# A change to a kernel

A Trainium2 kernel in raw Bass. Each change is traced through the code before it is run; then its result is given, and at the end why.

## The inputs

From the reference program:

~~~python
D_MODEL = 1024
BATCH = 1
SEQ = 1024
DEPTH = 1
HEAD_DIM = 64
GDN_HEADS = 6
GDN_DIM = GDN_HEADS * HEAD_DIM
GDN_CONV = 4
GDN_CHUNK = 64
NSA_HEADS = 6
NSA_KV_HEADS = 2
NSA_GROUP = NSA_HEADS // NSA_KV_HEADS
NSA_DIM = NSA_HEADS * HEAD_DIM
NSA_KV_DIM = NSA_KV_HEADS * HEAD_DIM
CMP_STRIDE = 16
CMP_LEN = 2 * CMP_STRIDE
SEL_BLOCK = 64
SEL_TOPK = 8
WINDOW = 512
Q_BLOCK = 128
CONV_CH = 256
CONV_WIDTH = 31
MIX_DIM = GDN_DIM + NSA_DIM + CONV_CH
D_FF = 2816
FFN_CONV = 3
ROPE_THETA = 10000.0
EPS = 1e-6
NEG = -1e30
FORCE = 1e4
SPLIT_SIZES = (GDN_DIM, GDN_DIM, GDN_DIM, GDN_DIM, GDN_HEADS, GDN_HEADS,
               NSA_DIM, NSA_KV_DIM, NSA_KV_DIM, NSA_KV_DIM, NSA_KV_DIM, NSA_KV_DIM, NSA_KV_DIM,
               3 * NSA_HEADS, 2 * CONV_CH)
IN_DIM = sum(SPLIT_SIZES)
kernel_name = "hybrid_gdn_nsa_conformer_block"
_drawn_inputs = setup_inputs
def setup_inputs(seed: int = 0) -> dict:
    key = jax.random.key(seed)
    ks = jax.random.split(key, 26)
    f32 = jnp.float32
    nrm = lambda k, shape, sc: jax.random.normal(k, shape, f32) * sc
    gain = lambda k, n: 1.0 + 0.05 * jax.random.normal(k, (DEPTH, n), f32)
    dt = jnp.exp(jax.random.uniform(ks[10], (DEPTH, GDN_HEADS), f32, math.log(1e-3), math.log(1e-1)))
    return {
        "x": jax.random.normal(ks[0], (BATCH, SEQ, D_MODEL), f32),
        "positions": (jnp.arange(SEQ, dtype=jnp.int32)[None, :]
                      + jax.random.randint(ks[1], (BATCH, 1), 0, SEQ, dtype=jnp.int32)),
        "norm_mix_pre": gain(ks[2], D_MODEL),
        "norm_mix_post": gain(ks[3], D_MODEL),
        "norm_ffn_pre": gain(ks[4], D_MODEL),
        "norm_ffn_post": gain(ks[5], D_MODEL),
        "w_in": nrm(ks[6], (DEPTH, D_MODEL, IN_DIM), D_MODEL ** -0.5),
        "w_out": nrm(ks[7], (DEPTH, MIX_DIM, D_MODEL), MIX_DIM ** -0.5),
        "gdn_conv_w": nrm(ks[8], (DEPTH, GDN_CONV, 3 * GDN_DIM), GDN_CONV ** -0.5),
        "gdn_a_log": jnp.log(jax.random.uniform(ks[9], (DEPTH, GDN_HEADS), f32, 1.0, 16.0)),
        "gdn_dt_bias": dt + jnp.log(-jnp.expm1(-dt)),
        "gdn_norm_g": gain(ks[11], HEAD_DIM),
        "nsa_cmp_wk": nrm(ks[12], (DEPTH, CMP_LEN, HEAD_DIM, HEAD_DIM), (CMP_LEN * HEAD_DIM) ** -0.5),
        "nsa_cmp_wv": nrm(ks[13], (DEPTH, CMP_LEN, HEAD_DIM, HEAD_DIM), (CMP_LEN * HEAD_DIM) ** -0.5),
        "nsa_cmp_pe_k": nrm(ks[14], (DEPTH, CMP_LEN, HEAD_DIM), 0.02),
        "nsa_cmp_pe_v": nrm(ks[15], (DEPTH, CMP_LEN, HEAD_DIM), 0.02),
        "cc_dw_w": nrm(ks[16], (DEPTH, CONV_WIDTH, CONV_CH), CONV_WIDTH ** -0.5),
        "cc_dw_b": nrm(ks[17], (DEPTH, CONV_CH), 0.02),
        "cc_ln_g": gain(ks[18], CONV_CH),
        "cc_ln_b": nrm(ks[19], (DEPTH, CONV_CH), 0.02),
        "ffn_w_up": nrm(ks[20], (DEPTH, D_MODEL, 2 * D_FF), D_MODEL ** -0.5),
        "ffn_conv_w": nrm(ks[21], (DEPTH, FFN_CONV, 2 * D_FF), FFN_CONV ** -0.5),
        "ffn_w_down": nrm(ks[22], (DEPTH, D_FF, D_MODEL), D_FF ** -0.5),
    }
def setup_inputs(seed=0):
    import zlib
    import numpy as np
    out = dict(_drawn_inputs(seed))
    spreads = {}
    factors = {'nsa_cmp_pe_k': 22.322, 'nsa_cmp_pe_v': 4.584, 'cc_dw_b': 3.027, 'cc_ln_b': 5.28}
    for name, (base, spread) in spreads.items():
        noise = np.random.default_rng([zlib.crc32(name.encode()), seed]).standard_normal(out[name].shape)
        drawn = base * np.exp(spread * noise) if base else spread * noise
        out[name] = __import__('jax').numpy.asarray(drawn.astype(out[name].dtype))
    for name, factor in factors.items():
        out[name] = (out[name] * factor).astype(out[name].dtype)
    return out
~~~

## The kernel

This version passes the check below. Parts that the changes do not touch are left out, as marked.

~~~python
import math
from contextlib import ExitStack
import numpy as np
import concourse.bass as bass
from concourse import mybir
F32 = mybir.dt.float32
BF16 = mybir.dt.bfloat16
I32 = mybir.dt.int32
F32R = mybir.dt.float32r
ACT = mybir.ActivationFunctionType
ALU = mybir.AluOpType
AX = mybir.AxisListType
P = 128
S = 1024
D = 1024
NT = S // P
KD = D // P
# ... lines 18 to 62 left out
    def view(self, at, shape, dtype=F32):
        words = int(np.prod(shape)) // (2 if dtype == BF16 else 1)
        v = self.arena[:, at:at + words]
        if dtype != F32:
            v = v.bitcast(dtype)
        if len(shape) > 1:
            names = " ".join(f"d{i}" for i in range(len(shape)))
            v = v.rearrange(f"p ({names}) -> p {names}", **{f"d{i}": n for i, n in enumerate(shape)})
        return v
# ... lines 72 to 78 left out
        self.sem, self.n = sem, 0
# ... lines 80 to 85 left out
SPLIT_W = 1.0 / 64
def inv_freq():
    return (1.0 / (np.float32(THETA) ** (np.arange(0, HD, 2, dtype=np.float32) / np.float32(HD)))).astype(np.float32)
PC_GMIX, PC_GFFN, PC_GCONV, PC_CCW, PC_CCB, PC_LNG, PC_LNB, PC_GNG = 0, 8, 16, 52, 114, 116, 118, 120
# ... lines 90 to 92 left out
def gdn_prepare(t):
    steps = [("A1a", t), ("A1r", t), ("A1s", t), ("A1n", t), ("A1b", t), ("A2a", t), ("A2b", t), ("A3a", t), ("A3b", t)]
    for l in range(LEVELS):
        steps.append(("M", t, l))
        if 1 <= l < LEVELS - 1:
            steps.append(("X", t, l))
        steps.append(("XT", t, l))
    return steps + [("A4", t)]
def gdn_scan(t):
    return [(s, t, c) for c in range(2) for s in ("B1", "B3", "C1", "B2")] + [("C1r", t), ("C1s", t), ("C1n", t), ("C2", t)]
# ... lines 103 to 110 left out
def nsa_scores():
    steps = []
    for t, kind, kv in GROUPS:
        if kind == 1 and kv == 0:
            steps += [("Nq", t, 0), ("Nq", t, 1), ("Nc1", t)]
# ... lines 116 to 120 left out
def nsa_ranks(t):
    return [("Nc1b", t)] + [("Nr", t, kv, part) for kv in range(KV) for part in range(RANK_PARTS) if chosen(t)]
def nsa_blocks(name):
    return [[(name, t, kind, kv, b) for b in range(*key_blocks(t, kind))] for t, kind, kv in GROUPS]
def ring(sizes, ends):
    at, places, after = 0, [], []
# ... lines 127 to 133 left out
        places.append(at)
        after.append(old[-1] if old else None)
        at += n
# ... lines 137 to 143 stand in the diff
    "r": sum(map(nsa_ranks, range(NT)), []),
    "t": sum(nsa_blocks("NT"), []),
# ... lines 146 to 165 stand in the diff
assert not any(list(left) for left in _next.values())
HT = NT // 2
CLASSIC = 3
RING = 5
UP_KINDS = "ccsssssssssssssssss"
SEVEN = [j for j in range(CLASSIC, NF) if UP_KINDS[j - CLASSIC] == "s"]
A1, A2, B1, B2 = "a1", "a2", "b1", "b2"
def up_order():
    order = []
    for j in range(CLASSIC, NF):
        if j in SEVEN:
            own = [(i, j) for i in (1, 5, 6, 2, 7, 4, 3)]
        else:
            own = [(i, j) for i in (A1, A2, B1, B2)]
# ... lines 180 to 183 left out
MULTS = up_order()
PRODUCTS = len(MULTS)
# ... lines 186 to 217 left out
LATE = {
# ... lines 219 to 230 left out
    "wo_hi": ("w_hi", 28),
# ... lines 232 to 246 left out
    "dn_hi": ("w_hi", 36 + 2 * CLASSIC + PRODUCTS),
# ... lines 248 to 251 left out
    "wo_lv": ("conv_done", 9),
    "wo_used": ("b_dm", 16),
    "up_c1": ("rot_mul", 16),
    "up_conv": ("up_conv", 0),
    "f_y": ("cc_ag", 8),
    "wo_lo": ("w_lo", 28),
    "x1": ("h_lo", 8),
    "v_lo": ("rot", 32),
    "up_lo": ("w_lo", 33),
    "up_prod": ("ident_ready", 2),
    "dn_lo": ("w_lo", 33 + 2 * CLASSIC + PRODUCTS),
    "fin": ("h_lo", 16),
    "wo_st0": ("w_st0", 160),
    "wo_st1": ("w_st1", 112),
    "xr_in0": ("x_in0", 32),
    "xr_in1": ("x_in1", 32),
    "xr_in2": ("gmix_in", 16),
    "up_st0": ("x_in2", 32),
    "up_st1": ("x_in3", 32),
    "up_st2": ("w_gate", 192),
    "dn_st0": ("w_st0", 224),
    "dn_st1": ("w_st1", 176),
    "dn_st2": ("w_st2", 112),
    "dn_st3": ("w_st3", 64),
    "x1r0": ("x_in0", 80),
    "x1r1": ("x_in1", 80),
    "x1r2": ("gpost_in", 32),
    "x1r3": ("gp_in", 32),
    "sw_st0": ("vcbd_in", 32),
# ... lines 281 to 290 left out
def build(nc, a, out, scratch, qkv_mid, act_mid):
    ctx = ExitStack()
    with ctx:
        sem_names = {}
        def sem(name):
            if name not in sem_names:
                sem_names[name] = ctx.enter_context(nc.semaphore(name))
            return sem_names[name]
        def late(name, value=0):
            early, base = LATE[name]
            return sem(early), base + value
        arena_at = -(-nc.sbuf_base // 32) * 32
        arena = ctx.enter_context(nc.sbuf_tensor("arena", [P, 53200], F32))
        R = Regions(arena)
# ... lines 305 to 312 left out
        h_p = rounded("h_p", 0, [KD, S])
        h_q = rounded("h_q", 8192, [KD, S])
# ... lines 315 to 502 left out
        cmpe = mix2([NSLC, NSLC])
        assert m2[0] <= 48224
        wo_at = [8192, 10240, 26624, 14336, 16384, 18432, 12288, 24576]
# ... lines 506 to 511 stand in the diff
        gpost_mix = R.view(32768, [D])
        gffn = R.view(33792, [D])
        h2_p = rounded("h2_p", 34816, [2, KD, S // 2])
        h2_q = rounded("h2_q", 43008, [2, KD, S // 2])
# ... lines 516 to 521 left out
        up_st = [R.view(w, [KD, P]) for w in up_at]
        up_p = [rounded(f"up_p{c}", w + 1024, [KD, P]) for c, w in enumerate(up_at)]
        up_q = [rounded(f"up_q{c}", w + 2048, [KD, P]) for c, w in enumerate(up_at)]
        y_up = [R.view(18432 + 1024 * c, [S]) for c in range(2)]
        dn_slot = (0, 1, 3, 2)
        dn_st = [R.view(slot_at[c], [D]) for c in dn_slot]
        dn_p = [rounded(f"dn_p{c}", slot_at[c] + 1024, [D]) for c in dn_slot]
        dn_q = [rounded(f"dn_q{c}", slot_at[c] + 2048, [D]) for c in dn_slot]
# ... lines 530 to 532 left out
        gpost_ffn = R.view(40960, [D])
        y_dn = R.view(43008, [NT, D])
        x1r = lambda t: y_dn[:, (t + HT) % NT]
        junk2 = R.view(41984, [D])
# ... lines 537 to 550 left out
        sw = [R.view(w, [2, KD, P]) for w in (28672, 20480)]
# ... lines 552 to 595 left out
        def conf_spread(act):
# ... lines 597 to 599 left out
            act.activation(lnr, lnr, ACT.Exp, scale=-0.5).then_inc(sem("cc_rs"), 1)
# ... lines 601 to 606 left out
        nsa_nt = [s for s in MIX if s[0] == "NT"]
# ... lines 608 to 615 left out
        def nt_turned(eng, step):
            _, turned, _, u = nt_at(step)
            eng.wait_ge(turned, u + 1)
# ... lines 619 to 642 left out
        def mixer_loads(sp):
            sp.wait_ge(sem("rot"), 4 * NT)
            sp.wait_ge(sem("w_lo"), 26)
            compress_load(sp, "nsa_cmp_wk", wck, "wck_in")
            sp.wait_ge(*late("qkv_st", 16 * 9))
            sp.wait_ge(sem("w_lo"), len(PIECES))
# ... lines 649 to 730 left out
        def mixer_pool(pool):
            def I1():
# ... lines 733 to 737 left out
                pool.tensor_tensor(o[:, 0, :], c_[:, 0, :], s_[:, 1, :], ALU.subtract).then_inc(sem("kc_rot"), 1)
# ... lines 739 to 741 left out
            def A1b(t):
# ... lines 743 to 752 left out
            def B1(t, c):
# ... lines 754 to 758 left out
            def A3a(t):
# ... lines 760 to 764 left out
            def XT(t, l):
# ... lines 766 to 770 left out
            def Nc1(t):
# ... lines 772 to 775 left out
            def add(t, n):
                if n == 0:
                    pool.wait_ge(sem("n_ot"), t + 1)
                else:
                    pool.wait_ge(sem("n_pt"), pt_use(("Nb", t, 0)) + 1)
                pool.tensor_tensor(oacc, oacc, otmp, ALU.add).then_inc(sem("n_acc"), 1)
            def Nc3(t):
                add(t, 0)
# ... lines 784 to 796 stand in the diff
            else:
                eng.wait_ge(*late("wo_lo", len([x for x in range(c + 1) if x not in WO_DVE])))
        def run(steps):
            for step in MIX:
                if step[0] in steps:
                    steps[step[0]](*step[1:])
        def mixer_act(act):
            flat = lambda x: x.rearrange("p h d -> p (h d)")
            def I0():
# ... lines 806 to 812 left out
            def I2():
                act.wait_ge(sem("kc_rot"), 2)
                act.activation(kct[:, 0], ck, ACT.Copy, scale=SPLIT_W)\
                    .then_inc(late("kc_hi")[0], 1)
            def I3():
                act.wait_ge(sem("kcT_mm"), 1)
                act.activation(kcs.rearrange("p k c -> p (k c)"), psum[:, 2, 256:256 + KV * CH], ACT.Copy).then_inc(sem("kcT_out"), 1)
            def I4():
                act.wait_ge(sem("vc_mm"), 1)
                act.wait_ge(sem("kc_zero"), 2)
                for kv, rows in enumerate(ck_rows):
                    vc = psum[rows, 3, HD:2 * HD]
                    for p in range(kv, kv + 2):
                        act.activation(vcbd[rows, p, HD * kv:HD * kv + HD], vc, ACT.Copy).then_inc(sem("vc_out"), 1)
                    act.activation(cv[rows], vc, ACT.Copy).then_inc(sem("vc_out"), 1)
            def A1a(t):
# ... lines 829 to 831 left out
            def A1s(t):
# ... lines 833 to 835 left out
                act.activation(rs, rs, ACT.Exp, scale=-0.5).then_inc(sem("g_rs"), 1)
            def A1b(t):
                act.wait_ge(sem("g_v"), t + 1)
                act.activation(flat(vt), psum[:, 0, 0:GDIM], ACT.Copy).then_inc(sem("g_vt"), 1)
            def A2a(t):
                act.wait_ge(sem("g_t1"), t + 1)
                act.activation(kTn, psum[:, 1, 0:GDIM].rearrange("p (h c) -> p h c", h=3), ACT.Copy).then_inc(sem("g_kT"), 1)
            def A2b(t):
                act.wait_ge(sem("g_t2"), 2 * t + 2)
                act.activation(flat(qT), psum[:, 1, 0:GDIM], ACT.Copy).then_inc(sem("g_qT"), 1)
            def A3a(t):
                act.wait_ge(sem("g_D"), t + 1)
                act.activation(flat(DTc), psum[:, 0, 0:GDIM], ACT.Exp).then_inc(sem("g_DT"), 1)
            def A4(t):
                act.wait_ge(sem("g_uwm"), 2 * t + 1)
                act.activation(flat(uu[t % 2]), psum[:, 0, 0:GDIM], ACT.Copy).then_inc(sem("g_uw"), 1)
                act.wait_ge(sem("g_uwm"), 2 * t + 2)
                act.activation(nwq[t % 2][:, :, 0:4:3], psum[:, 1, 0:GDIM].rearrange("p (h c d) -> p h c d", h=3, c=2), ACT.Copy, scale=-1.0).then_inc(sem("g_uw"), 1)
            def C1(t, c):
# ... lines 855 to 859 left out
                act.activation(flat(on)[rows], psum[rows, 2, 0:GDIM], ACT.Copy).then_inc(sem("c_oc"), 1)
                act.activation(flat(sq2)[rows], psum[rows, 2, 0:GDIM], ACT.Square).then_inc(sem("c_sq"), 1)
            def C1s(t):
                act.wait_ge(sem("c_ss"), t + 1)
                act.activation(rs2, ss2, ACT.Ln, bias=eps_c, scale=1.0 / HD).then_inc(sem("c_ln"), 1)
                act.wait_ge(sem("c_ln"), t + 1)
                act.activation(rs2, rs2, ACT.Exp, scale=-0.5).then_inc(sem("c_rs"), 1)
            def Nq(t, kv):
                act.wait_ge(sem("n_ptm"), pt_use(("Nq", t, kv)) + 1)
                act.activation(qstk[kv].rearrange("p g c -> p (g c)"), psum[:, 6, 0:GDIM], ACT.Copy).then_inc(sem("n_pt"), 1)
            def Nc1(t):
                act.wait_ge(sem("n_csc"), t + 1)
                act.activation(flat(csc), flat(csc), ACT.Exp).then_inc(sem("n_cex"), 1)
            def Nc2(t):
                u = pt_use(("Nc2", t))
                act.wait_ge(sem("n_ptm"), u + 1)
                act.activation(ptc.rearrange("p h c -> p (h c)"), psum[:, 6, 0:GDIM], ACT.Copy).then_inc(sem("n_pt"), 1)
            def Nidx(t):
                act.wait_ge(sem("n_ptm"), pt_use(("Nidx", t)) + 1)
                act.activation(selT[0:NSLC], psum[0:NSLC, 6, 0:2 * P].rearrange("p (k c) -> p k c", k=KV), ACT.Copy).then_inc(sem("n_pt"), 1)
            def Nx(t, kind, h):
# ... lines 881 to 884 left out
                if p_after[u] is not None:
                    t_, kind_, kv_ = GROUPS[p_after[u] // GRP]
                    nt_turned(act, ("NT", t_, kind_, kv_, key_blocks(t_, kind_)[1] - 1))
                act.activation(probs(u), s_psum(u, n), ACT.Exp,
                               bias=nmx[:, u % 2:u % 2 + 1], accum_out=psums[:, NH * kind + h:NH * kind + h + 1]).then_inc(sem("n_exp"), 1)
            def NT_(*of):
                x = nsa_nt.index(("NT",) + of)
                nt_turned(act, ("NT",) + of)
                bank, _, done, _ = nt_at(("NT",) + of)
                act.activation(pt[x % 2].rearrange("p g c -> p (g c)"), psum[:, bank, 0:GDIM], ACT.Copy).then_inc(done, 1)
            def Nu(t, kind, kv):
                rows = (LO, HI)[kv]
                act.wait_ge(sem("n_om"), GROUPS.index((t, kind, kv)) + 1)
                for tok in (LO, HI):
                    act.activation(ot[rows, :, tok], psum[tok, 7, 0:GDIM // 2].rearrange("p (g c) -> p g c", g=GRP), ACT.Copy)\
                        .then_inc(late("n_ou")[0], 1)
            def No(t):
                act.wait_ge(sem("n_ptm"), pt_use(("No", t)) + 1)
# ... lines 903 to 909 stand in the diff
                    nt_turned(act, nsa_nt[-1])
                if c == 6:
                    act.wait_ge(sem("b_S"), 4 * NT)
# ... lines 913 to 919 stand in the diff
                else:
                    act.wait_ge(sem("n_ptm"), pt_use(("Nq", NT - 1, 1)) + 1)
                mix_split_hi(act, t)
            run(dict(I0=I0, I2=I2, I3=I3, I4=I4, WO=WO, WM=WM, A1a=A1a, A1s=A1s, A1b=A1b, A2a=A2a, A2b=A2b, A3a=A3a, A4=A4, C1=C1, C1s=C1s, Nq=Nq, Nc1=Nc1, Nc2=Nc2,
                     Nidx=Nidx, Nx=Nx, NT=NT_, Nu=Nu, No=No))
        def mixer_dve(v):
# ... lines 926 to 932 left out
            def I1():
# ... lines 934 to 939 left out
            def I2():
                v.wait_ge(*late("kc_hi", 1))
                v.scalar_tensor_tensor(out=kct[:, 1], in0=kct[:, 0], scalar=1.0 - 1.0 / SPLIT_W, in1=ck, op0=ALU.mult, op1=ALU.add)\
                    .then_inc(late("kc_lo")[0], 1)
            def A1r(t):
                v.wait_ge(sem("g_sq"), 2 * t + 2)
                v.tensor_reduce(ss, sq, AX.X, ALU.add).then_inc(sem("g_ss"), 1)
            def A1n(t):
# ... lines 948 to 952 left out
            def A2b(t):
                v.wait_ge(sem("g_t2"), 2 * t + 2)
                v.tensor_copy(nwq[t % 2][:, :, 1:3].rearrange("p h c d -> p h (c d)"), psum[:, 0, 0:GDIM].rearrange("p (h c) -> p h c", h=3)).then_inc(sem("g_qgT"), 1)
            def A3a(t):
# ... lines 957 to 959 left out
            def A3b(t):
# ... lines 961 to 964 left out
            def M(t, l):
# ... lines 966 to 971 left out
            def X(t, l):
# ... lines 973 to 975 left out
            def XT(t, l):
# ... lines 977 to 982 left out
            def B1(t, c):
# ... lines 984 to 989 left out
            def B2(t, c):
# ... lines 991 to 996 left out
            def C1r(t):
                v.wait_ge(sem("c_sq"), 2 * t + 2)
                v.tensor_reduce(ss2, sq2, AX.X, ALU.add).then_inc(sem("c_ss"), 1)
# ... lines 1000 to 1005 left out
            def C2(t):
# ... lines 1007 to 1015 left out
            def Nc1(t):
# ... lines 1017 to 1023 left out
                v.tensor_tensor(csc, ps, bc(cmx, 2, CH), ALU.subtract).then_inc(sem("n_csc"), 1)
            def Nc1b(t):
# ... lines 1026 to 1029 left out
            def Nc3(t):
# ... lines 1031 to 1034 left out
            def Nr(t, kv, part):
                i4 = t - 4
                of_i, of_j = bc(imp, 1, NSLC), bc(imp, 2, NSLC)
                if part == 0:
# ... lines 1039 to 1041 left out
                    then(v.tensor_reduce(pg[:, 1:1 + CH], pcs, AX.X, ALU.add))
                    then(v.tensor_reduce(imp, pg[:, 1:1 + CH].rearrange("p (j i) -> p j i", i=4), AX.X, ALU.add))
# ... lines 1044 to 1051 left out
                else:
                    then(v.tensor_tensor(cmpg, cmpg, cmpe, ALU.add))
                    then(v.tensor_reduce(rank, cmpg, AX.X, ALU.add))
# ... lines 1055 to 1057 left out
            def Ns(t, kind, h):
# ... lines 1059 to 1062 left out
                v.tensor_reduce(nmx[:, u % 2:u % 2 + 1], s_psum(u, n), AX.X, ALU.max,
                                negate=True).then_inc(sem("n_mx"), 1)
            def Nb(t, kind):
# ... lines 1066 to 1068 left out
                v.wait_ge(sem("n_ptm"), pt_use(("Nb", t, kind)) + 1)
                if kind and t:
                    v.wait_ge(sem("n_ptm"), pt_use(("No", t - 1)) + 1)
                elif kind == 0:
                    v.wait_ge(sem("n_acc"), 2 * t + 1)
# ... lines 1074 to 1086 stand in the diff
                pe.wait_ge(sem("graw"), 1)
                pe.wait_ge(sem("mix_consts"), 1)
                pe.wait_ge(sem("cat_out"), 4)
                for i, m in enumerate((Ucum, SL, half_ones[0], half_ones[1])):
# ... lines 1091 to 1100 left out
            def I1():
                pe.wait_ge(sem("cat_out"), 4)
                compress(kcat, wck, 0, "wck_in", "kc_mm")
            def I2():
# ... lines 1105 to 1111 stand in the diff
                for p in range(3):
                    ins = pe.transpose(psum[:, bank, p * P:(p + 1) * P], src[:, p * P:(p + 1) * P], ident)
                return ins.then_inc(sem(s), 1)
            flat = lambda x: x.rearrange("p h d -> p (h d)")
            def A1a(t):
# ... lines 1117 to 1125 left out
            def A1b(t):
# ... lines 1127 to 1130 left out
            def A2a(t):
                blocks(1, flat(kn), "g_t1")
            def A2b(t):
# ... lines 1134 to 1157 left out
            def A3a(t):
# ... lines 1159 to 1165 left out
            def A3b(t):
                pe.wait_ge(sem("g_DT"), t + 1)
                products(0, qT, "g_qk2")
            def M(t, l):
# ... lines 1170 to 1177 left out
            def X(t, l):
# ... lines 1179 to 1181 left out
            def XT(t, l):
# ... lines 1183 to 1187 left out
            def A4(t):
# ... lines 1189 to 1193 left out
            def B1(t, c):
# ... lines 1195 to 1210 left out
            def B2(t, c):
# ... lines 1212 to 1218 left out
            def B3(t, c):
# ... lines 1220 to 1226 left out
            def C2(t):
# ... lines 1228 to 1242 left out
            def Nc1(t):
# ... lines 1244 to 1259 left out
            def Nc3(t):
# ... lines 1261 to 1315 left out
            def NV(t, kind, kv, b):
                _, _, done, u = nt_at(("NT", t, kind, kv, b))
                pe.wait_ge(done, u + 1)
                x = nsa_nt.index(("NT", t, kind, kv, b))
# ... lines 1320 to 1331 left out
            def Nb(t, kind):
                pt_free(("Nb", t, kind))
# ... lines 1334 to 1341 left out
                    ins = pe.transpose(psum[:, 6, p * P:(p + 1) * P], flat(oacc)[:, p * P:(p + 1) * P], ident)
                ins.then_inc(sem("n_ptm"), 1)
            def WP(k):
# ... lines 1345 to 1351 stand in the diff
            act.wait_ge(sem("n_pt"), pt_use(("No", t)) + 1)
            act.wait_ge(sem("cc_act"), 2)
            if t >= 4:
                act.wait_ge(*late("wo_mm", max(x for x in range(t) if mixp_of(x) == mixp_of(t)) + 1))
            act.activation(mix_p[mixp_of(t)], mix[:, :, t * P:(t + 1) * P], ACT.Copy, scale=SPLIT_W).then_inc(sem("mx_hi"), 1)
        def mix_split_lo(v, t):
            v.wait_ge(sem("mx_hi"), t + 1)
            tok = slice(t * P, (t + 1) * P)
            v.scalar_tensor_tensor(out=mix_q[:, :, tok], in0=mix_p[mixp_of(t)], scalar=1.0 - 1.0 / SPLIT_W, in1=mix[:, :, tok],
                                   op0=ALU.mult, op1=ALU.add).then_inc(sem("mx_lo"), 1)
        def wout_product(pe, t, ks, first, last):
# ... lines 1363 to 1365 left out
            for k in ks:
                if t < 2:
                    wo_ready(pe, k)
                for x, w in ((mix_p[mixp_of(t)], wo_p[k]), (mix_q[:, :, t * P:(t + 1) * P], wo_q[k])):
                    for n in range(2):
                        ins = pe.matmul(wm_ps[WM_SLOT[t]][:, n * 512:(n + 1) * 512], x[:, k], w[:, n * 512:(n + 1) * 512],
                                        start=first and k == ks[0] and w is wo_p[k], stop=True, skip_group_check=True)
# ... lines 1373 to 1379 left out
            for x in W_STEPS:
                if x[0] in steps:
                    steps[x[0]](int(x[1:]))
# ... lines 1383 to 1393 stand in the diff
            sp.wait_ge(sem("b_S"), 4 * NT)
            sp.wait_ge(sem("c_m"), 2 * NT)
            for t in range(3):
# ... lines 1397 to 1406 left out
        def wout_act(act):
            def W1(t):
# ... lines 1409 to 1412 left out
                act.activation(wrs[:, t:t + 1], wss[:, t:t + 1], ACT.Ln, bias=eps_w, scale=1.0 / D).then_inc(late("w_ln")[0], 1)
                act.wait_ge(*late("w_ln", t + 1))
                act.activation(wrs[:, t:t + 1], wrs[:, t:t + 1], ACT.Exp, scale=-0.5).then_inc(late("w_rs")[0], 1)
            def WN(t):
# ... lines 1417 to 1419 left out
                act.activation(wrs[:, NT + t:NT + t + 1], wss[:, NT + t:NT + t + 1], ACT.Ln, bias=eps_c, scale=1.0 / D).then_inc(late("v_ln")[0], 1)
                act.wait_ge(*late("v_ln", t + 1))
                act.activation(wrs[:, NT + t:NT + t + 1], wrs[:, NT + t:NT + t + 1], ACT.Exp, scale=-0.5).then_inc(late("v_rs")[0], 1)
            def H(t):
                act.wait_ge(*late("v_tp", t + 1))
                act.activation(h2_of(h2_p, t), tq_ps(t), ACT.Copy, scale=SPLIT_W)\
                    .then_inc(late("v_hi")[0], 1)
            wrun(dict(P=W1, N=WN, H=H, S=lambda t: mix_split_hi(act, t), X=lambda u: up_split_hi(act, u)))
        def wout_pool(pool):
            wrun(dict(X=lambda u: up_split_lo(pool, u)))
# ... lines 1430 to 1459 left out
        def wout_pe(pe):
# ... lines 1461 to 1467 left out
            def up_begin(u, ks=range(KD)):
                if ks[0] == 0:
                    if u == 0:
                        pe.wait_ge(*late("v_lo", HT))
                    pe.wait_ge(*late("up_lo", u + 1))
# ... lines 1473 to 1504 left out
        def mult_done(eng, i, j):
            eng.wait_ge(*late("up_mm", 2 * CLASSIC + mult_at(i, j) + 1))
        def part_done(eng, i, j):
            eng.wait_ge(*late("up_lo", 3 + LOWS.index(("l", i, j)) + 1))
# ... lines 1509 to 1523 left out
        def last_mult(eng, *forms):
            eng.wait_ge(*late("up_mm", 2 * CLASSIC + max(n for n, m in enumerate(MULTS) if m[0] in forms) + 1))
# ... lines 1526 to 1538 left out
        def pair_landed(eng, j):
            eng.wait_ge(*late(f"sw_st{j % 2}", 32 * ((j - CLASSIC) // 2 + 1)))
# ... lines 1541 to 1547 left out
        def spilled(eng, j):
            eng.wait_ge(*late(f"act_st{j % 2}", 16 * len([x for x in range(CLASSIC, j + 1) if x % 2 == j % 2])))
        def up_loads(sp):
            def unit_load(u):
                sp.wait_ge(*late("up_lo", u - 2))
# ... lines 1553 to 1568 left out
            def dn_load(kk):
# ... lines 1570 to 1578 left out
                else:
                    sp.wait_ge(*late("up_mm", 2 * CLASSIC + max(n for n in range(PRODUCTS) if n % RING == 3) + 1))
                down_load(sp, kk)
            up_run(dict(D=unit_load, d=load, x=lambda j: spill(sp, j), e=dn_load))
        def up_split_hi(act, u):
# ... lines 1584 to 1586 left out
            act.activation(up_p[up_slot(u)], up_st[up_slot(u)], ACT.Copy, scale=1.0 - SPLIT_W).then_inc(late("up_hi")[0], 1)
        def up_split_lo(pool, u):
            pool.wait_ge(*late("up_hi", u + 1 if u < 3 else 3 + HIGHS.index(("U", u)) + 1))
            pool.tensor_tensor(up_q[up_slot(u)], up_st[up_slot(u)], up_p[up_slot(u)], ALU.subtract).then_inc(late("up_lo")[0], 1)
# ... lines 1591 to 1594 left out
        def split_mult_hi(act, i, j):
            n = mult_at(i, j)
            if n >= RING:
                act.wait_ge(*late("up_mm", 2 * CLASSIC + n - RING + 1))
# ... lines 1599 to 1603 left out
            else:
                act.wait_ge(*late("up_mm", 2 * CLASSIC - 1))
# ... lines 1606 to 1609 left out
            act.activation(slab_p[n % RING], part_source(i, j), ACT.Copy, scale=1.0 - SPLIT_W).then_inc(late("up_hi")[0], 1)
        HIGHS = [x for x in UP_STEPS if x[0] in "Uh"]
        def split_mult_lo(pool, i, j):
            n = mult_at(i, j)
            pool.wait_ge(*late("up_hi", 3 + HIGHS.index(("h", i, j)) + 1))
            pool.tensor_tensor(slab_q[n % RING], part_source(i, j), slab_p[n % RING], ALU.subtract).then_inc(late("up_lo")[0], 1)
# ... lines 1616 to 1621 left out
        def up_act(act):
            for s in range(2):
                act.wait_ge(sem(f"x1_st{s}"), 16 * NT // 2)
            def tapped(g, j):
                act.activation(y_of(g, j), conv_source(g, j), ACT.Copy, scale=tap(2, 2 * j + g)).then_inc(late("up_tap")[0], 1)
# ... lines 1627 to 1643 left out
            def t_hi(i):
# ... lines 1645 to 1650 left out
                if i == 4:
                    act.wait_ge(*late("up_mm", 2 * CLASSIC))
                    prod_done(act, 1)
                act.activation(t_p[i], t_f[i], ACT.Copy, scale=SPLIT_W).then_inc(late("t_hi")[0], 1)
# ... lines 1655 to 1657 left out
            def copied(i, j):
# ... lines 1659 to 1662 left out
                act.activation(u_s[i], mult_ps(i, j), ACT.Copy).then_inc(late("c_cp")[0], 1)
# ... lines 1664 to 1673 left out
        def up_dve(v):
# ... lines 1675 to 1690 left out
            def t_sum(i):
# ... lines 1692 to 1696 left out
                v.tensor_tensor(t_f[i], t_f[x], t_f[y], ALU.subtract).then_inc(late("t_f")[0], 1)
            def t_lo(i):
                v.wait_ge(*late("t_hi", T_HIS.index((i,)) + 1))
                v.scalar_tensor_tensor(out=t_q[i], in0=t_p[i], scalar=1.0 - 1.0 / SPLIT_W, in1=t_f[i], op0=ALU.mult, op1=ALU.add)                    .then_inc(late("t_lo")[0], 1)
# ... lines 1701 to 1737 left out
        def up_pe(pe):
            pe.wait_ge(*late("v_lo", NT))
            for u in range(2 * CLASSIC):
                pe.wait_ge(*late("up_lo", u + 1 if u < 3 else 3 + LOWS.index(("L", u)) + 1))
# ... lines 1742 to 1744 left out
            for n, (i, j) in enumerate(MULTS):
# ... lines 1746 to 1760 left out
                for k in range(HT):
# ... lines 1762 to 1765 left out
                    else:
                        g, kh = divmod((A1, A2, B1, B2).index(i), 2)
# ... lines 1768 to 1779 left out
        def dn_split_hi(act, kk):
# ... lines 1781 to 1783 left out
            elif kk == 1:
                act.wait_ge(*late("up_mm", 2 * CLASSIC + max(n for n in range(PRODUCTS) if n % RING == 4) + 1))
            act.activation(dn_p[kk % 4], dn_st[kk % 4], ACT.Copy, scale=1.0 - SPLIT_W).then_inc(late("dn_hi")[0], 1)
        def dn_split_lo(eng, kk):
# ... lines 1788 to 1791 left out
            elif kk == 2:
                last_mult(eng, 2, A2, B2)
            eng.tensor_tensor(dn_q[kk % 4], dn_st[kk % 4], dn_p[kk % 4], ALU.subtract).then_inc(late("dn_lo")[0] if kk < 3 else sem("dn_lv"), 1)
        def dn_ready(eng, kk):
            eng.wait_ge(*late("dn_lo", kk + 1)) if kk < 3 else eng.wait_ge(sem("dn_lv"), kk - 2)
        def act_rows(kk):
            m, k = divmod(kk, NF)
            return act_f[k][:, HT * P * m:HT * P * (m + 1)]
# ... lines 1800 to 1806 stand in the diff
            if n >= 4:
                act_landed(sp, RELOADS[n - 4])
            sp.dma_start(act_rows(kk), act_mid[k][:, HT * P * m:HT * P * (m + 1)]).then_inc(sem(f"act_ld{n % 4}"), 16)
        def act_split_hi(act, kk):
            act.wait_ge(*late("up_prod", min(kk, NF - 1) + 1))
            if CLASSIC <= kk % NF < NF - 1:
# ... lines 1813 to 1815 left out
            elif kk == 2:
                last_mult(act, 2, A2, B2)
            elif kk:
                last_mult(act, A1, B1)
# ... lines 1820 to 1822 left out
            act.activation(ap_p[kk % 4], act_rows(kk), ACT.Copy, scale=SPLIT_W).then_inc(late("ap_hi")[0], 1)
        def act_split_lo(v, kk):
            v.wait_ge(*late("ap_hi", kk + 1))
            v.scalar_tensor_tensor(out=ap_q[kk % 4], in0=ap_p[kk % 4], scalar=1.0 - 1.0 / SPLIT_W, in1=act_rows(kk),
# ... lines 1827 to 1830 left out
        def down_loads(sp):
            mult_done(sp, 4, SEVEN[-1])
            down_load(sp, 3)
            for j in range(CLASSIC, NF - 1):
                spilled(sp, j)
            sp.wait_ge(*late("up_mm", 2 * CLASSIC + PRODUCTS))
# ... lines 1837 to 1842 left out
            def stores(m):
                for t in range(HT * m, HT * m + HT):
                    for c in range(2 if t == NT - 1 else 1):
# ... lines 1846 to 1849 left out
                        cols = slice(c * D // 2, (c + 1) * D // 2) if t == NT - 1 else slice(0, D)
# ... lines 1851 to 1866 left out
        def down_act(act):
            act.preload_act_table_set("natural_log_exp_and_others")
            def norm(t):
                act.wait_ge(*late("dn_t", t + 1))
                if t == NT - 1:
# ... lines 1872 to 1878 left out
                    act.activation(wrs[:, t:t + 1], wss[:, t + 1:t + 2], ACT.Ln, bias=half_ss, scale=1.0 / D).then_inc(late("f_ln")[0], 1)
                else:
                    act.activation(junk2, dn_ps[t % HT], ACT.Square, accum_out=wss[:, t:t + 1]).then_inc(late("f_sq")[0], 1)
                    act.wait_ge(*late("f_sq", t + 1))
                    act.activation(wrs[:, t:t + 1], wss[:, t:t + 1], ACT.Ln, bias=eps_w, scale=1.0 / D).then_inc(late("f_ln")[0], 1)
                act.wait_ge(*late("f_ln", t + 1))
                act.activation(wrs[:, t:t + 1], wrs[:, t:t + 1], ACT.Exp, scale=-0.5).then_inc(late("f_rs")[0], 1)
# ... lines 1886 to 1985 left out
        def piece_load(sp, n):
            kind, c = PIECES[n]
            st, _ = piece(n)
            if 3 <= n < 22:
                sp.wait_ge(sem("w_lo"), n - 2)
            elif n == 23:
                sp.wait_ge(sem("w_lo"), 23)
            elif n == 24:
                sp.wait_ge(sem("w_lo"), 24)
# ... lines 1995 to 1998 left out
            elif n == 27:
                sp.wait_ge(sem("w_lo"), 25)
# ... lines 2001 to 2017 left out
        def split_hi(act, n):
# ... lines 2019 to 2022 left out
            elif kind == "q":
                act.wait_ge(sem("w_gate"), 32 * (1 + [k for k, _ in PIECES[:n]].count("q")))
                act.wait_ge(*late("qkv_st", 16 * 9))
                if c < 2:
                    act.wait_ge(sem("w_lo"), 22)
# ... lines 2028 to 2035 left out
            act.activation(p, st, ACT.Copy, scale=1.0 - SPLIT_W).then_inc(sem("w_hi"), 1)
        def split_lo(pool, n):
            st, (p, q) = piece(n)
            pool.wait_ge(sem("w_hi"), n + 1)
            pool.tensor_tensor(q, st, p, ALU.subtract).then_inc(sem("w_lo"), 1)
# ... lines 2041 to 2044 left out
        def h_lo(v, t):
            v.wait_ge(sem("h_hi"), t + 1)
            tok = slice(t * P, (t + 1) * P)
            v.scalar_tensor_tensor(out=h_q[:, :, tok], in0=h_p[:, :, tok], scalar=1.0 - 1.0 / SPLIT_W,
                                   in1=x_ps[t % 2].rearrange("p (k c) -> p k c", k=KD), op0=ALU.mult, op1=ALU.add).then_inc(sem("h_lo"), 1)
# ... lines 2050 to 2068 left out
        def q_hi(act, t):
            act.wait_ge(sem("rot"), 2 * NT + 2 * t + 2)
            act.activation(qs[t][:, :, 0], qtmp[t % 2], ACT.Copy, scale=1.0 - SPLIT_W).then_inc(sem("q_hi"), 1)
        def q_lo(pool, t):
            pool.wait_ge(sem("q_hi"), t + 1)
            pool.tensor_tensor(qs[t][:, :, 1], qtmp[t % 2], qs[t][:, :, 0], ALU.subtract).then_inc(sem("q_lo"), 1)
# ... lines 2075 to 2139 left out
        def _(pool):
# ... lines 2141 to 2154 left out
            for i in range(U_KC):
                for n in AFTER_CM.get(i, ()):
                    split_lo(pool, n)
                if 4 <= i < 4 + CONST_PARTS:
                    pool.wait_ge(sem("w_lo"), AFTER_CM[i][-1] + 1)
                    mixer_constants(pool, own_consts, i - 4)
            for t in range(NT):
# ... lines 2162 to 2168 left out
                pool.tensor_tensor(o[:, :, :, 0, :], vc[:, :, :, 0, :], vs[:, :, :, 1, :], ALU.subtract).then_inc(sem("rot"), 1)
# ... lines 2170 to 2172 left out
            for t in range(NT):
# ... lines 2174 to 2180 left out
                pool.tensor_tensor(o[:, :, :, 0, :], vc[:, :, :, 0, :], vs[:, :, :, 1, :], ALU.subtract).then_inc(sem("rot"), 1)
# ... lines 2182 to 2195 left out
        def _(act):
# ... lines 2197 to 2199 left out
            for t in range(NT):
# ... lines 2201 to 2203 left out
                act.activation(rms[:, t:t + 1], ssq[:, t:t + 1], ACT.Ln, bias=eps_c, scale=1.0 / D).then_inc(sem("ssq"), 1)
                act.wait_ge(sem("ssq"), 2 * t + 2)
                act.activation(rstd[:, t:t + 1], rms[:, t:t + 1], ACT.Exp, scale=-0.5).then_inc(sem("rms"), 1)
# ... lines 2207 to 2216 left out
            for i in range(U_KC):
                ps = cm_ps[i % 2]
                act.wait_ge(sem("cm_done"), i + 1)
                if i < U_CONV:
                    if i % 2 == 0:
                        act.activation(cacc[:, i // 2], ps, ACT.Copy, scale=1.0 / SPLIT_W).then_inc(sem("cu_out"), 1)
                    else:
                        act.activation(glu[i // 2], ps, ACT.Tanh, scale=0.5 / SPLIT_W).then_inc(sem("cu_out"), 1)
                elif i < U_Z:
# ... lines 2226 to 2229 left out
                    act.activation(y_qkv[c % 3], ps, ACT.Copy,
                                   scale=pcol[:, PC_GCONV + 27 + c:PC_GCONV + 28 + c]).then_inc(sem("tap0"), 1)
                else:
                    act.activation(zT[:, i - U_Z], ps, ACT.Silu, scale=1.0 / SPLIT_W).then_inc(sem("z_out"), 1)
# ... lines 2234 to 2239 left out
            for t in range(NT):
                act.wait_ge(sem("tm_done"), t + 1)
                act.activation(val[:, t], tm_bank("KV", t).rearrange("p (w c) -> p w c", w=4)[:, 1:4:2, :], ACT.Copy,
                               scale=1.0 / SPLIT_W).then_inc(sem("tm_act"), 1)
# ... lines 2244 to 2249 left out
            for t in range(NT):
                act.wait_ge(sem("tm_done"), NT + t + 1)
                ps = tm_bank("Q", t)
                act.activation(ab[:, t], ps[:, NH * HD:NH * HD + 2 * GH], ACT.Copy, scale=1.0 / SPLIT_W).then_inc(sem("ab_out"), 1)
                act.activation(gate[:, t], ps[:, NH * HD + 2 * GH:QCOLS], ACT.Copy, scale=1.0 / SPLIT_W).then_inc(sem("tm_act"), 1)
# ... lines 2255 to 2266 left out
            act.activation(stat_a, stat_b, ACT.Exp, scale=-1.0).then_inc(sem("gp_e"), 1)
# ... lines 2268 to 2270 left out
            act.activation(stat_c, ab[:, :, GH:], ACT.Exp, scale=-1.0).then_inc(sem("gp_e"), 1)
            act.activation(gate, gate, ACT.Exp, scale=-1.0).then_inc(sem("gp_e"), 1)
# ... lines 2273 to 2427 left out
        def _(pe):
            def unit(i, blocks=((0, 512), (512, 1024))):
                kind, c = ("cm", i) if i < U_KC else (("kc", "vc")[i - U_KC], 1)
                p, q = cm_w[c % 3] if i < U_KC else (kc_w, vc_w)[i - U_KC]
                pe.wait_ge(sem("w_lo"), PIECES.index((kind, c)) + 1)
# ... lines 2433 to 2468 left out
            for n, (name, t) in enumerate(TM_STEPS):
# ... lines 2470 to 2476 left out
                for k in range(KD):
                    if t == 0 and k % 2 == 0:
                        pe.wait_ge(sem("w_lo"), 1 + max(PIECES.index((name.lower(), c)) for c in range(k // 2 + 1)))
# ... lines 2480 to 2513 left out
~~~

## The check

Each version is built for the chip and then run in the instruction-level simulator with its race detector on. The run must end, and the outputs must be finite and agree with the reference within bounds. A version can fail by a data race, a semaphore race, a deadlock, NaN or inf, wrong values, a read of memory that it has not written, or a refusal by the build. The simulator fills memory that was never written with NaN and refuses most reads of bytes that still belong to an earlier tile.

## Change 1, to the kernel above

~~~diff
--- before.py
+++ after.py
@@ -137,7 +137,7 @@
     return places, after
 WO_EARLY = 5
 THREADS = {
-    "i": [("I0",), ("I1",), ("I2",), ("I3",), ("I4",)],
+    "i": [("I0",), ("I1",), ("IV",), ("I2",), ("I3",), ("I4",)],
     "g": sum(map(gdn_prepare, range(NT)), []),
     "c": sum(map(gdn_scan, range(NT)), []),
     "s": nsa_scores(),
@@ -146,20 +146,21 @@
     "v": sum((x + [("Nu",) + group] for x, group in zip(nsa_blocks("NV"), GROUPS)), []),
     "o": sum(([("Nc2", t), ("Nb", t, 1), ("Nc3", t), ("Nb", t, 0), ("No", t)] for t in range(NT)), []),
     "w": [("WO", c) for c in range(KD)],
+    "l": [("WL", c) for c in range(KD)],
     "m": [("WM", t) for t in range(3)],
     "p": [("WP", k) for k in range(WO_EARLY)],
 }
 ORDER = (
-    "gsgggiisggiiisgsssgsssssgtsssgvsvssssggtssssggstssgvsrsgvsgosoogstssvggvvsvsgsstsstsggsosssvvvgstsgt"
-    "sosssvvvgrosssgogcssoggsccscttggsssscvvgsttssvgcsgscssgvsvttggcvvtggoscssgsvvttsggvvvssossgttssggssv"
-    "rvtsgosooggvvgstssgccvvttssgvtsscggvvvttgsssgcvvtsggcotsgsvsvttsggrvvvcgcsogsgtctsssggvvgttccvggosgo"
-    "occggvvcctgsstssggcsgsgrrsrrrsvgvttsvggcsrvtvtsggcvcvcrsggrttvcgsvvtrtggsssocggvctssgcsvccvvsttgsgos"
-    "gcvvsstggsstsgvostggssscsgvvvsggosgosgsrrtrtgsggcgvvgrttcsggsgvvrrrttggcvcggssrcgvvssttggvvrgssttggc"
-    "cvgssvggvosgttccsggccvvttsscgvvttgvovstsgvtgcovvgggccsttggcsvvvgsoggstsoggssctsgsggssgvvrrggrttssgvr"
-    "vttccggvrrvvttsgccvvttgsrgccvvttsgsvvrtgvstocsgrvtgsgcvsggsvtctsggsvvgttsvggsosgcsvvtostggsvvttsggvv"
-    "scgostggsscsosgrrvvcsttggvvrrsttgrsvvrttscggvvrstvtgccssgcvvcrsrgcttsggvvttggcsvtvvsggocvssgtstggccg"
-    "vvsggttggvvgvotcssvggttcgvcvttsoggvmsvgtvstooggscvcccvgttsgsvvtctgvtsvtswcvtvvtcwvtvtvctvtcvwvttcvwv"
-    "vccocwcccwcmpppmwwopp"
+    "giigsggisiggiisgsssgsssssgtsssgvsvssssggtssssggstssgvsrsgvsgosoogstssvggvvsvsgsstsstsggsosssvvvgstsg"
+    "tsosssvvvgrosssgogcssoggsccscttggsssscvvgsttssvgcsgscssgvsvttggcvvtggoscssgsvvttsggvvvssossgttssggss"
+    "vrvtsgosooggvvgstssgccvvttssgvtsscggvvvttgsssgcvvtsggcotsgsvsvttsggrvvvcgcsogsgtctsssggvvgttccvggosg"
+    "ooccggvvcctgsstssggcsgsgrrsrrrsvgvttsvggcsrvtvtsggcvcvcrsggrttvcgsvvtrtggsssocggvctssgcsvccvvsttgsgo"
+    "sgcvvsstggsstsgvostggssscsgvvvsggosgosgsrrtrtgsggcgvvgrttcsggsgvvrrrttggcvcggssrcgvvssttggvvrgssttgg"
+    "ccvgssvggvosgttccsggccvvttsscgvvttgvovstsgvtgcovvgggccsttggcsvvvgsoggstsoggssctsgsggssgvvrrggrttssgv"
+    "rvttccggvrrvvttsgccvvttgsrgccvvttsgsvvrtgvstocsgrvtgsgcvsggsvtctsggsvvgttsvggsosgcsvvtostggsvvttsggv"
+    "vscgostggsscsosgrrvvcsttggvvrrsttgrsvvrttscggvvrstvtgccssgcvvcrsrgcttsggvvttggcsvtvvsggocvssgtstggcc"
+    "gvvsggttggvvgvotcssvggttcgvcvttsoggvmsvgtvstooggscvcccvgttsgsvvtctgvtsvtswlcvtvvtccwlvtvtcvtvtcvwtvc"
+    "ctvlvvpcwocccplwclpopwlmpmwlwl"
 )
 _next = {name: iter(steps) for name, steps in THREADS.items()}
 MIX = [next(_next[name]) for name in ORDER]
@@ -506,6 +507,7 @@
         wo_p = [rounded(f"wo_p{c}", w, [D]) for c, w in enumerate(wo_at)]
         wo_q = [rounded(f"wo_q{c}", w + 1024, [D]) for c, w in enumerate(wo_at)]
         wo_st = [R.view(w, [D]) for w in (48224, 49248)]
+        wo_land = [R.view(wo_at[c] + 1024, [D]) for c in (2, 5)]
         x1 = [R.view(20480 + 1024 * c, [D]) for c in range(2)]
         xr = [R.view(w, [D]) for w in (22528, 23552, 28672)]
         hn2 = xr
@@ -784,13 +786,19 @@
             def Nb(t, kind):
                 if kind == 0:
                     add(t, 1)
-            def WO(c):
+            def WL(c):
                 if c in WO_DVE:
                     return
                 pool.wait_ge(*late("wo_hi", c + 1))
-                pool.tensor_tensor(wo_q[c], wo_st[c % 2], wo_p[c], ALU.subtract).then_inc(late("wo_lo")[0], 1)
-            run(dict(I1=I1, WO=WO, A1b=A1b, B1=B1, A3a=A3a, XT=XT, Nc1b=Nc1, Nc3=Nc3, Nb=Nb))
-        WO_DVE = (3, 5, 7)
+                pool.tensor_tensor(wo_q[c], WO_IN[c], wo_p[c], ALU.subtract).then_inc(late("wo_lo")[0], 1)
+            run(dict(I1=I1, WL=WL, A1b=A1b, B1=B1, A3a=A3a, XT=XT, Nc1b=Nc1, Nc3=Nc3, Nb=Nb))
+        WO_DVE = (0, 1, 3, 5, 7)
+        WO_IN = {0: wo_st[0], 4: wo_st[0], 7: wo_st[0], 1: wo_st[1], 3: wo_st[1], 6: wo_st[1], 2: wo_land[0], 5: wo_land[1]}
+        def wo_landed(c):
+            if c in (2, 5):
+                return sem("act_ld0" if c == 2 else "act_ld1"), 16
+            s, n = {0: (0, 1), 4: (0, 2), 7: (0, 3), 1: (1, 1), 3: (1, 2), 6: (1, 3)}[c]
+            return late(f"wo_st{s}", 16 * n)
         def wo_ready(eng, c):
             if c in WO_DVE:
                 eng.wait_ge(*late("wo_lv", WO_DVE.index(c) + 1))
@@ -903,7 +911,7 @@
                 tok = slice(t * P, (t + 1) * P)
                 act.activation(mix[:, 3:6, tok], psum[:, 6, 0:GDIM].rearrange("p (h c) -> p h c", h=3), ACT.Copy).then_inc(sem("n_pt"), 1)
             def WO(c):
-                act.wait_ge(*late(f"wo_st{c % 2}", 16 * (c // 2 + 1)))
+                act.wait_ge(*wo_landed(c))
                 if c == 2:
                     act.wait_ge(sem("n_sm"), 2 * NH * NT)
                 if c == 3:
@@ -913,7 +921,7 @@
                 if c == 7:
                     act.wait_ge(sem("c_m"), 2 * NT)
                     act.wait_ge(*late("n_cv", NT))
-                act.activation(wo_p[c], wo_st[c % 2], ACT.Copy, scale=1.0 - SPLIT_W).then_inc(late("wo_hi")[0], 1)
+                act.activation(wo_p[c], WO_IN[c], ACT.Copy, scale=1.0 - SPLIT_W).then_inc(late("wo_hi")[0], 1)
             def WM(t):
                 if t:
                     act.wait_ge(sem("c_m"), 2 * NT)
@@ -1074,13 +1082,13 @@
                 grouped = lambda ap: ap.rearrange("p (k g) d -> p k g d", k=KV)
                 v.tensor_tensor(grouped(oacc if kind else otmp), psum[:, 6, 0:GDIM].rearrange("p (g k d) -> p k g d", g=GRP, k=KV),
                                 grouped(bc(coef, 2, HD)), ALU.mult).then_inc(sem("n_pt"), 1)
-            def WO(c):
+            def WL(c):
                 if c in WO_DVE:
                     v.wait_ge(*late("wo_hi", c + 1))
-                    v.tensor_tensor(wo_q[c], wo_st[c % 2], wo_p[c], ALU.subtract).then_inc(late("wo_lv")[0], 1)
+                    v.tensor_tensor(wo_q[c], WO_IN[c], wo_p[c], ALU.subtract).then_inc(late("wo_lv")[0], 1)
             def WM(t):
                 mix_split_lo(v, t)
-            run(dict(WO=WO, WM=WM, I1=I1, I2=I2, C2=C2, A1r=A1r, A1n=A1n, A2b=A2b, A3a=A3a, A3b=A3b, M=M, X=X, XT=XT, B1=B1, B2=B2, C1r=C1r,
+            run(dict(WL=WL, WM=WM, I1=I1, I2=I2, C2=C2, A1r=A1r, A1n=A1n, A2b=A2b, A3a=A3a, A3b=A3b, M=M, X=X, XT=XT, B1=B1, B2=B2, C1r=C1r,
                      C1n=C1n, Nc1=Nc1, Nc1b=Nc1b, Nc3=Nc3, Nr=Nr, Ns=Ns, Nb=Nb))
         def mixer_pe(pe):
             def I0():
@@ -1105,7 +1113,7 @@
                 pe.wait_ge(*late("kc_lo", 1))
                 pe.wait_ge(sem("gp_exp"), 6)
                 pe.transpose(psum[:, 2, 256:256 + KV * CH], kctf, ident).then_inc(sem("kcT_mm"), 1)
-            def I3():
+            def IV():
                 pe.wait_ge(sem("kc_mul"), 4)
                 compress(vcat, wcv, HD, "wcv_in", "vc_mm")
             def blocks(bank, src, s):
@@ -1345,7 +1353,7 @@
                 if k == 0:
                     pe.wait_ge(sem("g_uw"), 2 * NT)
                 wout_product(pe, 0, [k], k == 0, False)
-            run(dict(WP=WP, I0=I0, I1=I1, I2=I2, I3=I3, A1a=A1a, A1b=A1b, A2a=A2a, A2b=A2b, A3a=A3a, A3b=A3b, M=M, X=X, XT=XT, A4=A4, B1=B1, B2=B2, B3=B3,
+            run(dict(WP=WP, I0=I0, I1=I1, IV=IV, I2=I2, A1a=A1a, A1b=A1b, A2a=A2a, A2b=A2b, A3a=A3a, A3b=A3b, M=M, X=X, XT=XT, A4=A4, B1=B1, B2=B2, B3=B3,
                      C2=C2, Nq=Nq, Nc1=Nc1, Nc2=Nc2, Nc3=Nc3, Nidx=Nidx, Ns=Ns, NT=NT_, NV=NV, Nb=Nb, No=No))
         def mix_split_hi(act, t):
             act.wait_ge(sem("c_m"), 2 * t + 2)
@@ -1383,11 +1391,20 @@
         def wout_loads(sp):
             sp.wait_ge(sem("g_v"), NT)
             sp.wait_ge(sem("n_ptm"), pt_use(("Nq", NT - 1, 1)) + 1)
-            for c in range(KD):
-                if c >= 2:
-                    wo_ready(sp, c - 2)
-                sp.dma_start(wo_st[c % 2], a["w_out"][0, c * P:(c + 1) * P, :]).then_inc(late(f"wo_st{c % 2}")[0], 16)
+            def wo_load(c):
+                sp.dma_start(WO_IN[c], a["w_out"][0, c * P:(c + 1) * P, :]).then_inc(wo_landed(c)[0], 16)
+            wo_load(0)
+            wo_load(1)
             sp.wait_ge(sem("n_sm"), 2 * NH * NT)
+            wo_load(2)
+            for c, used in ((4, 0), (3, 1)):
+                wo_ready(sp, used)
+                wo_load(c)
+            nt_turned(sp, nsa_nt[-1])
+            wo_load(5)
+            for c, used in ((6, 3), (7, 4)):
+                wo_ready(sp, used)
+                wo_load(c)
             sp.dma_start(gpost_mix, a["norm_mix_post"][0].partition_broadcast(P)).then_inc(sem("gpost_in"), 16)
             sp.dma_start(gffn, a["norm_ffn_pre"][0].partition_broadcast(P)).then_inc(sem("gpost_in"), 16)
             sp.wait_ge(sem("n_ptm"), pt_use(("No", NT - 1)) + 1)
@@ -1800,7 +1817,7 @@
         RELOADS = [NF * m + k for m in range(2) for k in range(CLASSIC, NF - 1)]
         def act_landed(eng, kk):
             n = RELOADS.index(kk)
-            eng.wait_ge(sem(f"act_ld{n % 4}"), 16 * (n // 4 + 1))
+            eng.wait_ge(sem(f"act_ld{n % 4}"), 16 * (n // 4 + (2 if n % 4 < 2 else 1)))
         def act_reload(sp, kk):
             m, k = divmod(kk, NF)
             n = RELOADS.index(kk)
~~~

### Trace

1. The hunks, in order.
 - `THREADS["i"]` gains `IV` between `I1` and `I2`.
 - `THREADS` gains thread `l` of eight `WL` steps, and `ORDER` is rewritten.
 - `wo_land` adds views at `wo_at[c] + 1024` for c = 2 and 5.
 - Pool `WO` becomes `WL`. `WO_DVE` goes from (3, 5, 7) to (0, 1, 3, 5, 7). `WO_IN` and `wo_landed` are new and use `act_ld0` and `act_ld1`.
 - ACT `WO` waits on `wo_landed(c)` and reads `WO_IN[c]`.
 - DVE `WO` becomes `WL` over five chunks and increments `wo_lv`, which lives on `conv_done`.
 - PE `I3` is renamed `IV` and so runs before PE `I2`.
 - `wout_loads` issues loads in the order 0, 1, 2, 4, 3, 5, 6, 7.
 - `act_landed` expects one more 16 on `act_ld0` and `act_ld1`.

2. PE `IV`. It runs `pe.wait_ge(sem("kc_mul"), 4)` and then `compress(vcat, wcv, HD, "wcv_in", "vc_mm")`. Is the product of `I1` still being read when bank 3 is written again? The wait on `kc_mul` stays with the moved body, and it counts four multiplies. Their code is left out. The consumer, ACT `I4`, still waits `vc_mm` 1 and reads `psum[rows, 3, HD:2 * HD]`. PE `I2` writes bank 2 from column 256 and keeps its own `kc_lo` and `gp_exp` waits. ACT `I3` waits `kcT_mm` before `I4`, and both producers stand earlier in `MIX`. No printed line makes `IV` depend on `I2`. The load of `wcv` is left out, so its gate cannot be read. Nothing printed here fails.

3. Tail of `ORDER`. The w letters come to three in the ninth line and five in the last, eight in all. The l letters come to two and six, also eight. The m letters come to one and two, which is three, and p has five. Every l follows its own w, so DVE or Pool subtracts after ACT has been asked for `wo_hi`. The first p comes after the second l, and `WP(0)` needs only chunk 0. That order has no cycle.

4. The two new landing places. `wo_at[2] + 1024` is 27648 and `wo_at[5] + 1024` is 19456, the same words as `wo_q[2]` and `wo_q[5]`. `pool.tensor_tensor(wo_q[c], WO_IN[c], wo_p[c], ALU.subtract)` for chunk 2, and DVE's `v.tensor_tensor` with the same operands for chunk 5, therefore write in place over their first input with an identical pattern. Does ACT still read those words then? Both subtracts wait `wo_hi` c + 1, which ACT increments when its copy of chunk c completes. The old lifetime of the words is guarded for chunk 2 by `sp.wait_ge(sem("n_sm"), 2 * NH * NT)`, the same wait ACT had before writing `wo_p[2]`. For chunk 5 the guard is `nt_turned(sp, nsa_nt[-1])`. The earlier tenants of 19456 are not all printed.

5. Staging reuse. Slot `wo_st[0]` carries 0, 4, 7 and `wo_st[1]` carries 1, 3, 6.
 - Chunk 4 waits `wo_ready(sp, 0)`, which is `wo_lv` 1, so `conv_done` 10.
 - Chunk 3 waits `wo_ready(sp, 1)`, `conv_done` 11.
 - Chunk 6 waits `wo_ready(sp, 3)`, `conv_done` 12.
 - Chunk 7 waits `wo_ready(sp, 4)`. The Pool list up to 4 is [2, 4], so `w_lo` 30.

 Each wait covers the previous tenant's subtract, and that subtract follows ACT's read. Thresholds on `wo_st0` are 16, 32, 48 with one load in flight per semaphore. The Trainium skill's page on DMA bandwidth and descriptors warns against two in-flight DMAs sharing a semaphore, and here a reload is issued only after the previous one was consumed. SP issues 4 before 3 while ACT needs 3 first, but 4 needs only chunk 0, so there is no cycle.

6. `act_ld0` and `act_ld1`. Each takes one early 16, which `wo_landed` awaits. Later `act_landed` for n = 0 waits 32, for n = 1 waits 32, for n = 2 waits 16 and for n = 4 waits 48. With one extra 16 on the first two, these are exact.

7. Totals on the semaphores whose split changed. `wo_hi` is based at `w_hi` 28 and ACT still adds eight, giving 36. `dn_hi` is `36 + 2 * CLASSIC + PRODUCTS`, so that base agrees. For `w_lo`, `"wo_lo": ("w_lo", 28)` is the base. Before the change Pool did chunks 0, 1, 2, 4, 6, five increments, giving 33, and `"up_lo": ("w_lo", 33)` matched that. After the change Pool does `if c in WO_DVE: return` for 0, 1, 3, 5, 7 and increments for 2, 4, 6 only. `w_lo` ends the mixer at 31.

8. Does anything add the missing two? DVE's two extra increments go to `late("wo_lv")`, which is `conv_done` (9 up to 14 instead of 12). No hunk alters `LATE`, and `late()` returns `base + value` with base 33. So the up phase starts at 31 and its waits assume 33.

9. Run the up phase. `up_split_lo` for units 0, 1, 2 takes `w_lo` to 32, 33, 34. `pe.wait_ge(*late("up_lo", u + 1))` with u = 0 needs 34, so PE starts unit 0 only after the third split. For u = 1 it needs 35, hence a fourth split. Being late by two is not a hazard for data, but it may already close a cycle through slot reuse. `unit_load(3)` waits `up_lo` 1, value 34, which is reached. `unit_load(4)` waits 35, reached once unit 3 has been split. The lag moves on through the slabs.

10. The last trips. After N low splits in the up phase the counter holds 31 + N, and the wait for the N-th asks for 33 + N. Every wait therefore needs two later splits. The total is 6 + `PRODUCTS` up splits and then three `dn_lo` splits (kk < 3; later ones go to `dn_lv`). The final value of `w_lo` is 31 + 6 + `PRODUCTS` + 3 = 40 + `PRODUCTS`. `dn_ready` for kk = 1 asks for 33 + 6 + `PRODUCTS` + 2 = 41 + `PRODUCTS`, and kk = 2 asks for 42 + `PRODUCTS`. Neither value is ever reached.

11. An earlier stop is likely. `split_mult_hi` waits for product n - `RING` on `up_mm` before refilling a slab. PE cannot run its last two products until two down splits have counted. `dn_split_lo` for kk = 2 waits `last_mult`, and `down_loads` waits `late("up_mm", 2 * CLASSIC + PRODUCTS)`. Whichever wait stops first, PE or a neighbour hangs.

12. Would the `conv_done` surplus give an early pass elsewhere? The entries of `LATE` around it are partly left out, so no other name on `conv_done` can be checked. The printed `wo_lv` waits, 10 to 14, are matched by five increments.

13. Weighing. The staging reuse, the in-place subtract and the `act_ld` shift close on printed waits, apart from the unprinted tenants of step 4. The count on `w_lo` does not close: two increments moved to another semaphore while `up_lo` and `dn_lo` kept base 33. That shortage exists on every schedule and only makes waits later, so it produces no wrong data before it stops the run. The forecast is that the kernel hangs in the up or down phase.

Verdict before the run: it deadlocks (chance of passing: 4 in 100).

### Result

The version deadlocked.

~~~text
DeadlockException: Deadlock detected!
simulate(): machine quiescent with 13 timeline(s) still parked — deadlock:
  Core 0: PL waits for ACT, ACT waits for PE, PE waits for PL.
  Core 0: PL is stuck at I-1277 (TensorTensor, kernel.py:1607): w_hi (Sem115) is 39 and must be >= 40. ACT I-3091 (Activation, kernel.py:1604) would add 1, but comes 5 instructions after I-3082, where ACT is stuck; 173 more instructions would add to it.
  Core 0: ACT is stuck at I-3082 (Activation, kernel.py:1442): h_tp (Sem140) is 14 and must be >= 15. PE I-13021 (Matmult, kernel.py:1483) would add 1, but comes 25 instructions after I-12995, where PE is stuck; 1 more instruction would add to it.
  Core 0: PE is stuck at I-12995 (EventSemaphore, just before
~~~

## Trying a fix

Steps 7 to 9 found it: `w_lo` is two short. PL's `w_hi` 39, needing 40, means three up splits; PE's cut wait is likely `up_lo` 35 against 34. Rebase `up_lo` and `dn_lo` to 31; three loads per staging slot likewise rebase `dn_st0` to 208, `dn_st1` to 160.

~~~diff
--- before.py
+++ after.py
@@ -259,7 +259,7 @@
     "x1": ("h_lo", 8),
     "v_lo": ("rot", 32),
-    "up_lo": ("w_lo", 33),
+    "up_lo": ("w_lo", 31),
     "up_prod": ("ident_ready", 2),
-    "dn_lo": ("w_lo", 33 + 2 * CLASSIC + PRODUCTS),
+    "dn_lo": ("w_lo", 31 + 2 * CLASSIC + PRODUCTS),
     "fin": ("h_lo", 16),
     "wo_st0": ("w_st0", 160),
@@ -271,6 +271,6 @@
     "up_st1": ("x_in3", 32),
     "up_st2": ("w_gate", 192),
-    "dn_st0": ("w_st0", 224),
-    "dn_st1": ("w_st1", 176),
+    "dn_st0": ("w_st0", 208),
+    "dn_st1": ("w_st1", 160),
     "dn_st2": ("w_st2", 112),
     "dn_st3": ("w_st3", 64),
~~~

Pool's three increments end at `w_lo` 31, so each up and down wait names its own split again. The staging semaphores end the mixer at 160 + 48 and 112 + 48, which the new down bases match; the old ones would have stopped the down phase. Left open are the unprinted names on `conv_done`, now ending at 14, and the unprinted tenants under the new landing places. A pass is the likelier outcome. Chance of passing: 82 in 100.

The patched version passed the check.

The run confirms the four rebased counts together, in the simulator; the patched version was not run on a chip. It cures the fault, adds no order and gives up no part of the change. That the old `dn_st0` and `dn_st1` bases would have stopped the down phase follows from the count, but no run tested those hunks alone. The waits on those two names are among the left-out lines. PE's wait for 35 rests on a line of the message that is cut, and the `w_hi` reading on the left-out base of `up_hi`. The printed code shows no other place to mend.

## Why change 1 failed

The rule is from the code: for each later wait to name its own increment, a base on a shared semaphore must equal what its earlier users add. A base too high asks for counts that come later than meant or never. Before the change Pool made five low splits of w_out and each staging slot took four loads, so the old bases agreed. The same rule covers `dn_st0` and `dn_st1`, a shortage that the run did not reach. The waits are real semaphore waits, so a chip would hang too.

The trace in hindsight. The forecast of a deadlock was right. Steps 7 and 8 decided it.

Step 9 ends with "The lag moves on through the slabs", which is false: in the failing run the fourth up split, which would bring 35, is never made. Pool is held at its `w_hi` wait, and the count stays at 34 by the printed splits.

Steps 5 and 13 hold for the reuse of the staging slots by the w_out chunks. Steps 7 and 13 missed a second shortage, in the totals: after w_out `w_st0` ends at 208 and `w_st1` at 160, while the down phase still expected 224 and 176.

Step 11 guessed at slab refills; the result puts Pool's stop at an up split. Steps 2, 4 and 12 rested partly on left-out lines. The patched version, which leaves those parts alone, settles their doubts for the simulator.

To carry over. When a change moves increments from one semaphore to another, or changes how many loads each gets, recount the final value of every touched semaphore and compare it with the base of each later phase that shares it, DMA staging semaphores included.
